# Forward pass of a recurrent, expert, convolution and retention network

A Trainium2 kernel in Tile, and a series of changes to it. Each change is traced through the code, then its result is given.

Weights stream from DRAM in `[128, 1024]` chunks on the sync queue, and `split_chunk` turns each one into an F32R high part on ScalarE and a low part on VectorE. TensorE accumulates three products per chunk in PSUM tiles of tag `ps`, and ScalarE, VectorE and GpSimd turn the results into tiles of the tags `t8`, `t4` and `t2`, each with a fixed number of slots. In the first block, generators in `self.side` place the recurrence of one head pair between the projections of the next, one piece per `step`. The expert block gathers tokens into four groups of 128, runs 16 experts in fours and scatters the sums back, and a conditional block handles groups that hold more than 128 tokens. Semaphores are generated from the tracked reads and writes of each tile, and a tile waits for a slot of its tag at its first write.

## The inputs

The reference program's inputs, by name, type and shape:

~~~text
x: float32 [1, 256, 1024]
c: float32 [1, 1024]
ctx: float32 [1, 256, 1024]
c_ctx: float32 [1024]
w_mod: float32 [1, 1024, 6144]
b_mod: float32 [1, 6144]
norm1_g: float32 [1, 1024]
norm2_g: float32 [1, 1024]
hg_w_in: float32 [1, 1024, 5120]
hg_lb_fwd: float32 [2, 1024]
hg_lb_bwd: float32 [2, 1024]
hg_gnorm: float32 [1, 128]
hg_w_out: float32 [1, 1024, 1024]
pool_w_in: float32 [0, 1024, 1024]
pool_w_grp: float32 [0, 4, 256, 256]
pool_scale: float32 [0, 1024]
pool_w_out: float32 [0, 1024, 1024]
router_w: float32 [1024, 16]
router_b: float32 [16]
moe_w_gate: float32 [1, 16, 1024, 256]
moe_w_up: float32 [1, 16, 1024, 256]
moe_w_down: float32 [1, 16, 256, 1024]
final_g: float32 [1024]
norm_mix_2: float32 [4, 1024]
norm_ffn_2: float32 [4, 1024]
ret_w_in_2: float32 [2, 1024, 6144]
ret_q_norm_2: float32 [2, 256]
ret_k_norm_2: float32 [2, 256]
ret_gn_w_2: float32 [2, 2048]
ret_gn_b_2: float32 [2, 2048]
ret_w_out_2: float32 [2, 2048, 1024]
conv_pw1_w_2: float32 [1, 1024, 2048]
conv_pw1_b_2: float32 [1, 2048]
conv_dw_w_2: float32 [1, 31, 1024]
conv_dw_b_2: float32 [1, 1024]
conv_ln_w_2: float32 [1, 1024]
conv_ln_b_2: float32 [1, 1024]
conv_pw2_w_2: float32 [1, 1024, 1024]
conv_pw2_b_2: float32 [1, 1024]
sb_w_in_2: float32 [1, 1024, 3072]
sb_q_norm_2: float32 [1, 64]
sb_k_norm_2: float32 [1, 64]
sb_w_out_2: float32 [1, 1024, 1024]
ffn_w1_2: float32 [4, 1024, 4096]
ffn_w2_2: float32 [4, 4096, 1024]
final_norm_2: float32 [1024]
~~~

## The kernel

This version passes the check below. Parts that the changes do not touch are left out, as marked.

~~~python
import math
from contextlib import ExitStack, nullcontext
import numpy as np
import concourse.bass as bass
from concourse import mybir
from concourse.masks import make_identity
F32 = mybir.dt.float32
F32R = mybir.dt.float32r
BF16 = mybir.dt.bfloat16
I32 = mybir.dt.int32
AF = mybir.ActivationFunctionType
OP = mybir.AluOpType
AX = mybir.AxisListType
D = 1024
T = 256
EPS = 1e-6
NEXP = 16
RH = 4
SBH = 16
TAPS = 31
NRAW = 5
NSPL = 5
PAD = TAPS - 1
BIG = 1e30
class Build:
    def __init__(self, tc, a, ctx, dump=None):
        self.tc, self.nc, self.a, self.dump = tc, tc.nc, a, dump
        pool = lambda **k: ctx.enter_context(tc.tile_pool(**k))
        self.cp = pool(name="cp", bufs=1)
        self.wp = pool(name="wp", bufs=NSPL)
        self.p8 = pool(name="p8", bufs=9)
        self.p4 = pool(name="p4", bufs=5)
        self.p2 = pool(name="p2", bufs=12)
        self.pt = pool(name="pt", bufs=16)
        self.pe = pool(name="pe", bufs=8)
        self.ps = pool(name="ps", bufs=8, space=bass.MemoryType.PSUM)
        self.side = []
        self.n = 0
        self.traced = 0
        self.loaded = 0
        self.used = 0
        self.raw = {}
        self.spl = {}
        self.nchunks = a["w"].shape[0]
    def nm(self, s):
        self.n += 1
        return f"{s}_{self.n}"
    def t8(self, shape, dt=F32):
        return self.p8.tile(shape, dt, tag="t8", name=self.nm("t8"))
    def t4(self, shape, dt=F32):
        return self.p4.tile(shape, dt, tag="t4", name=self.nm("t4"))
    def t2(self, shape, dt=F32):
        return self.p2.tile(shape, dt, tag="t2", name=self.nm("t2"))
    def tiny(self, shape, dt=F32):
        return self.pt.tile(shape, dt, tag="tiny", name=self.nm("tiny"))
    def psum(self, shape):
        return self.ps.tile(shape, F32, tag="ps", name=self.nm("ps"))
    def load_chunk(self):
        i = self.loaded
        r = self.wp.tile([128, 1024], F32, tag="raw", bufs=NRAW, name=f"raw_{i}")
        self.nc.sync.dma_start(r, self.a["w"][i])
        self.raw[i] = r
        self.loaded += 1
    def split_chunk(self):
        i = self.traced
        while self.loaded <= min(i + NRAW - 1, self.nchunks - 1):
            self.load_chunk()
        r = self.raw.pop(i)
        hi = self.wp.tile([128, 1024], F32R, tag="hi", name=f"whi_{i}")
        lo = self.wp.tile([128, 1024], F32R, tag="lo", name=f"wlo_{i}")
        self.nc.scalar.activation(hi, r, AF.Copy)
        self.nc.vector.tensor_sub(lo, r, hi.bitcast(F32))
        self.spl[i] = (hi, lo)
        self.traced += 1
    def chunk(self, cols):
        while self.traced <= min(self.used + NSPL - 2, self.nchunks - 1):
            self.split_chunk()
        c = self.spl.pop(self.used)
        self.used += 1
        return [t.rearrange("p (k c) -> p k c", c=cols) for t in c]
    def mm_a(self, out, w, x, ks=range(8)):
        nc = self.nc
        wh, wl = w
        for i, (ww, j) in enumerate(((wh, 0), (wl, 0), (wh, 1))):
            for k in ks:
                nc.tensor.matmul(out, ww[:, k], x[j][:, k], start=(i == 0 and k == 0), stop=(i == 2 and k == 7))
    def mm_b(self, out, w, x, tok, k0, nk, first, last):
        nc = self.nc
        wh, wl = w
        for i, (ww, j) in enumerate(((wh, 0), (wl, 0), (wh, 1))):
            for k in range(nk):
                nc.tensor.matmul(out, x[j][:, k0 + k, tok], ww[:, k], start=(first and i == 0 and k == 0),
                                 stop=(last and i == 2 and k == nk - 1))
    def tok(self, tt):
        return slice(tt * 128, (tt + 1) * 128)
    def lnexp(self):
        ins = self.nc.scalar.preload_act_table_set("natural_log_exp_and_others")
        self.tc.keep_in_program_order(ins)
        return ins
    def after(self, ins):
        return self.tc.issue_after(ins.ins)
    def step(self):
        for g in list(self.side):
            if next(g, StopIteration) is StopIteration:
                self.side.remove(g)
    def flush(self):
        while self.side:
            self.step()
    def proj_part(self, xs, pt, cs):
        for c in cs:
            w = self.chunk(512)
            for i, x in enumerate(xs):
                for tt in range(2):
                    self.mm_b(pt[2 * i + tt], w, x, self.tok(tt), 2 * c, 2, c == 0, c == 3)
    def proj_tok(self, xs, evac, pt=None):
        if pt is None:
            pt = [self.psum([128, 512]) for _ in range(2 * len(xs))]
            self.proj_part(xs, pt, range(4))
        for i in range(len(xs)):
            for tt in range(2):
                evac(i, tt, pt[2 * i + tt])
        self.step()
    def proj_feat(self, x):
        p = self.psum([128, 2, 256])
        for mt in range(2):
            self.mm_a(p[:, mt], self.chunk(128), x)
        return p
    def new_acc(self):
        return [[self.psum([128, 512]) for _ in range(2)] for _ in range(2)]
    def out_chunks(self, srcs, acc, first=True, last=True, hold=0, done=None, step=(), tmajor=False):
        n = len(srcs)
        ws = []
        for c in range(n):
            ws.append(self.chunk(1024))
            if c < n - hold:
                for tt in range(2):
                    for half in range(2):
                        self.out_mm(acc, ws[c], srcs[c], tt, half, first and c == 0, last and c == n - 1)
            if c in step:
                self.step()
        order = [(tt, half) for tt in range(2) for half in range(2)]
        for tt, half in order if tmajor else sorted(order, key=lambda o: o[1]):
            for c in range(n - hold, n):
                self.out_mm(acc, ws[c], srcs[c], tt, half, first and c == 0, last and c == n - 1)
            if done is not None:
                with self.tc.high_priority(400):
                    done(tt, half)
    def out_mm(self, acc, w, src, tt, half, first, last):
        (xh, xl), k = src
        self.mm_b(acc[tt][half], [t[:, :, half * 512:(half + 1) * 512] for t in w], (xh, xl), self.tok(tt), k, 1, first, last)
    def hilo(self, src, shape=None, hi=None, lo=None):
        hi_ = hi if hi is not None else self.t8(shape, F32R)
        lo_ = lo if lo is not None else self.t8(shape, F32R)
        self.nc.scalar.activation(hi_, src, AF.Copy)
        self.nc.vector.tensor_sub(lo_, src, hi_.bitcast(F32))
        return hi_, lo_
    def consts(self):
        nc, a, cp = self.nc, self.a, self.cp
        def c(name, shape, dt=F32):
            return cp.tile(shape, dt, tag=name, name=name)
# ... lines 161 to 178 left out
    def late_consts(self):
        nc, a, cp = self.nc, self.a, self.cp
        for n, shape, dt in (("tri", [128, 192], I32), ("trig", [128, 2, 256], F32), ("negu", [128, 2, 128], F32),
                             ("blk", [128, 128], F32), ("dmask", [128, 32], F32), ("mbias", [128, 384], F32), ("sort", [128, 2, 128], F32)):
            t = cp.tile(shape, dt, tag=n, name=n)
            nc.sync.dma_start(t, a[n])
            setattr(self, n, t)
        self.rw = cp.tile([128, 8, 32], F32, tag="rw", name="rw")
        nc.gpsimd.memset(self.rw, 0.0)
        nc.gpsimd.dma_start(self.rw[:, :, 0:16], a["rw"])
        self.rb = cp.tile([128, 16], F32, tag="rb", name="rb")
        nc.gpsimd.dma_start(self.rb, a["rb"].partition_broadcast(128).rearrange("p a d -> p (a d)"))
        self.ones1 = cp.tile([128, 128], F32, tag="ones1", name="ones1")
        nc.gpsimd.memset(self.ones1, 1.0)
    def col(self, name):
        o, n = COLS[name]
        return self.colv[:, o:o + n]
    def bcast_row(self, i):
        t = self.t4([128, 1024])
        self.nc.gpsimd.dma_start(t, self.a["rows"][i:i + 1].partition_broadcast(128).rearrange("p a d -> p (a d)"))
        return t
    def rpow(self, e):
        r = self.tiny([128, e.shape[1]])
        self.nc.gpsimd.tensor_tensor(r, e, self.mhalf[:, :e.shape[1]], op=OP.pow)
        return r
    def sq_half(self, src, ms, h):
        junk = self.t2([128, 512])
        self.nc.scalar.activation(junk, src[:, h * 512:(h + 1) * 512], AF.Square, scale=1.0 / 32, accum_out=ms[:, h:h + 1])
# ... lines 207 to 216 left out
    def norm_rstd(self, src):
        return self.rpow(self.mean_sq(src))
    def transposes(self, src, k0, n=4):
        pt = self.psum([128, n, 128])
        for k in range(n):
            self.nc.tensor.transpose(pt[:, k], src[:, (k0 + k) * 128:(k0 + k + 1) * 128], self.ident)
        return pt
    def mods(self):
        g = self.mods_gen()
        while True:
            try:
                next(g)
            except StopIteration as e:
                return e.value
    def load_mod(self):
        i = self.mloaded
        if i >= self.a["wm"].shape[0]:
            return
        t = self.t8([128, 4, 512])
        self.nc.sync.dma_start(t, self.a["wm"][i])
        self.mraw.append(t)
        self.mloaded += 1
    def mods_gen(self):
        nc = self.nc
        p = self.psum([128, 512])
        for g in range(2):
            if not self.mraw:
                self.load_mod()
            w = self.mraw.pop(0)
            for k in range(4):
                nc.tensor.matmul(p[32 * k:32 * k + 32], self.c2[:, 4 * g + k], w[:, k], start=(g == 0), stop=(g == 1),
                                 tile_position=(0, 32 * k))
            yield True
            if not self.mraw:
                self.load_mod()
        r = self.t2([128, 512])
        nc.scalar.activation(r, p, AF.Copy)
        yield True
        return r
    def mod_cols(self, r, dst, bcol, h):
        nc = self.nc
        pt = self.psum([128, 4, 2])
        for k in range(4):
            nc.tensor.matmul(pt[:, k], r[:, k * 128:(k + 1) * 128], self.sel2, start=True, stop=True)
        nc.vector.tensor_add(dst[:, 4 * h:4 * h + 4], pt, bcol[:, 4 * h:4 * h + 4].unsqueeze(2).to_broadcast([128, 4, 2]))
    def mod_scale(self, A, g, h):
        s = slice(4 * h, 4 * h + 4)
        self.nc.vector.scalar_tensor_tensor(A[:, s], A[:, s], 1.0, g[:, s].unsqueeze(2).to_broadcast([128, 4, 2]), op0=OP.add, op1=OP.mult)
    def mod_bcast(self, r, dst, brow, h):
        nc = self.nc
        s = slice(h * 512, (h + 1) * 512)
        if h == 0:
            nc.gpsimd.dma_start(dst, self.a["rows"][brow:brow + 1].partition_broadcast(128).rearrange("p a d -> p (a d)"))
        p = self.psum([128, 512])
        nc.tensor.matmul(p, self.sel4, r, start=True, stop=True)
        nc.vector.tensor_add(dst[:, s], p, dst[:, s])
    def later(self, fn, lag=1):
        def g():
            for _ in range(lag):
                yield
            fn()
        self.side.append(g())
    def first_mods(self):
# ... lines 280 to 283 left out
        self.c2 = cp.tile([128, 8, 32], F32, tag="c2", name="c2")
# ... lines 285 to 300 left out
    def modulate(self, xt, A, B, i, hl, half):
        nc = self.nc
        hi, lo = hl
        for h in (2 * half, 2 * half + 1):
            for k in (2 * h, 2 * h + 1):
                nc.vector.tensor_scalar(xt[:, k], xt[:, k], A[:, k, i:i + 1], B[:, k, i:i + 1], op0=OP.mult, op1=OP.add)
            s = slice(2 * h, 2 * h + 2)
            self.hilo(xt[:, s], hi=hi[:, s], lo=lo[:, s])
    def block_one(self):
        nc, cp = self.nc, self.cp
        self.first_mods()
        B1 = cp.tile([128, 8, 2], F32, tag="B1", name="B1")
        A1 = cp.tile([128, 8, 2], F32, tag="A1", name="A1")
# ... lines 314 to 347 left out
    def hgrn(self, hc, hl):
        nc, cp = self.nc, self.cp
        lb = cp.tile([128, 2, 8], F32, tag="lb", name="lb")
        oml = cp.tile([128, 2, 8], F32, tag="oml", name="oml")
# ... lines 352 to 356 left out
        smask = cp.tile([128, 576], BF16, tag="smask", name="smask")
        nc.vector.memset(smask, 1.0)
        nc.vector.memset(smask.rearrange("p (a b) -> p a b", b=64)[:, :, 0:1], 0.0)
        ones = cp.tile([128, 256], BF16, tag="ones", name="ones")
# ... lines 361 to 363 left out
        for cb in range(2):
            cs = slice(cb * 512, (cb + 1) * 512)
            def ev(i, tt, p):
                if i == 0:
                    nc.scalar.activation(vc[:, tt, cs], p, AF.Copy)
                else:
                    nc.vector.tensor_copy(vl[:, tt, cs], p)
            self.proj_tok([hc, hl], ev, None if cb else self.vpt)
        gs = {}
        def gproj(pr):
            g = self.t2([128, 2, 256])
            p = self.proj_feat(hl)
            with self.after(self.last_exp):
                nc.scalar.activation(g, p, AF.Sigmoid)
            nc.vector.scalar_tensor_tensor(g, p, self.col("gnorm"), g, op0=OP.mult, op1=OP.mult)
            gs[pr] = g
            self.step()
        yh = self.t8([128, 8, 256], F32R)
        yl = self.t8([128, 8, 256], F32R)
        self.A2 = cp.tile([128, 8, 2], F32, tag="A2", name="A2")
        self.B2 = cp.tile([128, 8, 2], F32, tag="B2", name="B2")
        g1 = self.t4([128, 1024])
        bm = self.col("bmod")
        def a2(r, h):
            self.mod_cols(r, self.A2, bm[:, 32:40], h)
            self.mod_scale(self.A2, self.col("norm2"), h)
        def mod_seq():
            for h in range(2):
                r = yield from self.mods_gen()
                self.later(lambda r=r, h=h: self.mod_bcast(r, g1, 0, h))
            for h in range(2):
                r = yield from self.mods_gen()
                self.later(lambda r=r, h=h: self.mod_cols(r, self.B2, bm[:, 24:32], h))
        self.modg = mod_seq()
        for pr in range(4):
            if pr:
                gproj(pr - 1)
            self.hgrn_pair(pr, hc, hl, vc, vl, gs, yh, yl, lb, oml, smask, ones)
        assert next(self.modg, None) is None
        r = self.mods()
        self.later(lambda r=r: a2(r, 0))
        self.step()
        gproj(3)
        r2 = self.mods()
        self.later(lambda: a2(r2, 1), 2)
        self.step()
        self.g2 = self.t4([128, 1024])
        for h in range(2):
            r = self.mods()
            self.later(lambda r=r, h=h: self.mod_bcast(r, self.g2, 1, h), 2)
            self.step()
        self.step()
        acc = self.new_acc()
        uh = self.t8([128, 8, 256], F32R)
        ul = self.t8([128, 8, 256], F32R)
        self.xr = []
        ms = [self.tiny([128, 2]) for _ in range(2)]
        def done(tt, h):
            s = slice(h * 512, (h + 1) * 512)
            ks = slice(4 * h, 4 * h + 4)
            xt = self.x[:, tt, s]
            nc.vector.tensor_mul(acc[tt][h], acc[tt][h], g1[:, s])
            nc.vector.tensor_add(xt, acc[tt][h], xt)
            self.hilo(self.transposes(xt, 0), hi=uh[:, ks, self.tok(tt)], lo=ul[:, ks, self.tok(tt)])
            self.sq_half(self.x[:, tt], ms[tt], h)
            if h == 1:
                self.xr.append(self.norm_rstd(ms[tt]))
        self.router_prep()
        srcs = [((yh, yl), k) for k in range(8)]
        self.out_chunks(srcs[:4], acc, last=False, step=(0, 1, 2, 3))
        self.flush()
        self.out_chunks(srcs[4:], acc, first=False, hold=4, done=done, tmajor=True)
        self.u = (uh, ul)
    def router_prep(self):
        nc, cp = self.nc, self.cp
        v = nc.vector
        p = self.psum([128, 1])
        for k in range(8):
            o = 32 * (k % 4)
            nc.tensor.matmul(p[o:o + 32], self.rw[:, k], self.B2[:, k, 0:1], start=(k < 4), stop=(k > 3), tile_position=(0, o))
        cb = self.t2([128, 128])
        v.tensor_copy(cb, p.to_broadcast([128, 128]))
        q = self.psum([128, 16])
        nc.tensor.matmul(q, cb, self.sel16, start=True, stop=True)
        self.rc = cp.tile([128, 16], F32, tag="rc", name="rc")
        v.tensor_copy(self.rc, q)
        v.tensor_mul(self.rw, self.rw, self.A2[:, :, 0:1].to_broadcast([128, 8, 32]))
    def hgrn_pair(self, pr, hc, hl, vc, vl, gs, yh, yl, lb, oml, smask, ones):
        nc = self.nc
        heads = (2 * pr, 2 * pr + 1)
        gate = lambda: self.after(self.last_exp) if pr else nullcontext()
        pq = self.proj_feat(hl)
        q = self.t2([128, 2, 256])
        with gate():
            nc.scalar.activation(q, pq, AF.Sigmoid)
        nc.vector.tensor_mul(q, pq, q)
        self.step()
        dirs = []
        for d in range(2):
            f = self.t4([128, 2, 2, 256])
            kk = self.t4([128, 2, 2, 256])
            for mt in range(2):
                if mt:
                    self.step()
                next(self.modg, None)
                pz = self.psum([128, 2, 256])
                w = self.chunk(128)
                for i, x in enumerate((hc, hl)):
                    self.mm_a(pz[:, i], w, x)
                h = heads[mt]
                with gate():
                    nc.scalar.activation(f[:, :, mt], pz, AF.Sigmoid)
                    nc.scalar.activation(kk[:, :, mt], pz, AF.Sigmoid, scale=-1.0)
                nc.vector.tensor_scalar(f[:, :, mt], f[:, :, mt], oml[:, d, h:h + 1], lb[:, d, h:h + 1], op0=OP.mult, op1=OP.add)
                nc.scalar.activation(kk[:, :, mt], kk[:, :, mt], AF.Copy, scale=oml[:, d, h:h + 1])
            dirs.append((f, kk))
            if d == 1:
                self.side.append(self.hgrn_side(pr, heads, q, dirs, vc, vl, gs, yh, yl, smask, ones))
            self.step()
    def hgrn_prep(self, d, q, f, kk, smask, ones):
        nc = self.nc
        nc.scalar.activation(f, f, AF.Ln)
        R = self.t2([128, 2, 256])
        cum = self.t2([128, 2, 256])
        cf = cum.rearrange("p a b -> p (a b)")
        ll = f[:, 1].rearrange("p m t -> p (m t)")
        for i in range(2):
            o, z = (R[:, i, ::-1], f[:, 0, i, ::-1]) if d == 0 else (R[:, i], f[:, 0, i])
            nc.vector.tensor_tensor_scan(o, ones, z, 0.0, op0=OP.mult, op1=OP.add)
        if d == 0:
            nc.vector.tensor_tensor_scan(cf, smask[:, 0:512], ll, 0.0, op0=OP.mult, op1=OP.add)
        else:
            nc.vector.tensor_tensor_scan(cf[:, ::-1], smask[:, 1:513][:, ::-1], ll[:, ::-1], 0.0, op0=OP.mult, op1=OP.add)
        kc = self.t2([128, 2, 256])
        if d == 0:
            nc.scalar.activation(kc[:, :, 0:255], R[:, :, 1:256], AF.Exp)
            nc.vector.memset(kc[:, :, 255:256], 1.0)
        else:
            nc.scalar.activation(kc[:, :, 1:256], R[:, :, 0:255], AF.Exp)
            nc.vector.memset(kc[:, :, 0:1], 1.0)
        nc.gpsimd.tensor_mul(kc, kc, kk[:, 0])
        c3 = cf.rearrange("p (c b) -> p c b", b=64)
        ri, li = (31, 63) if d == 0 else (32, 0)
        dd = self.t2([128, 8, 64])
        nc.vector.tensor_sub(dd, c3, c3[:, :, ri:ri + 1].to_broadcast([128, 8, 64]))
        d4 = self.t2([128, 8, 64])
        nc.vector.tensor_sub(d4, c3[:, :, li:li + 1].to_broadcast([128, 8, 64]), c3)
        q3 = q.rearrange("p a (c b) -> p (a c) b", b=64)
        k3 = kk[:, 1]
        aq = self.t2([128, 8, 64])
        ak = dd.rearrange("p (a c) b -> p a (c b)", a=2)
        nc.scalar.activation(aq, dd, AF.Exp)
        nc.scalar.activation(ak, ak, AF.Exp, scale=-1.0)
        nc.vector.tensor_mul(aq, aq, q3)
        nc.vector.tensor_mul(ak, ak, k3)
        nc.scalar.activation(cum, cum, AF.Exp)
        el = self.tiny([128, 8])
        nc.vector.tensor_copy(el, c3[:, :, li])
        self.last_exp = nc.scalar.activation(d4, d4, AF.Exp)
        nc.vector.tensor_mul(cum, cum, q)
        kt = d4.rearrange("p (a c) b -> p a (c b)", a=2)
        nc.vector.tensor_mul(kt, kt, k3)
        return kc, aq, ak, cum, kt, el
    def hgrn_side(self, pr, heads, q, dirs, vc, vl, gs, yh, yl, smask, ones):
        nc = self.nc
        with self.after(self.lnexp()):
            res = [self.hgrn_prep(d, q, *dirs[d], smask, ones) for d in range(2)]
        yield
        yield
        yield
        Pt = {}
        for tt in range(2):
            pS = self.psum([128, 2, 192])
            for i in range(2):
                for d in range(2):
# ... lines 539 to 543 left out
                    if d == 0:
                        nc.tensor.matmul(pS[0:64, i, 0:64], akf[:, ca], aq[:, ca], start=True, stop=True)
                        nc.tensor.matmul(pS[64:128, i, 64:128], akf[:, cb], aq[:, cb], start=True, stop=True)
                        nc.tensor.matmul(pS[0:64, i, 64:128], ktf[:, ca], qtf[:, cb], start=True, stop=True)
                    else:
                        nc.tensor.matmul(pS[64:128, i, 0:64], ktf[:, cb], qtf[:, ca], start=True, stop=True)
                        nc.tensor.matmul(pS[0:64, i, 128:192], akf[:, ca], aq[:, ca], start=True, stop=True)
                        nc.tensor.matmul(pS[64:128, i, 128:192], akf[:, cb], aq[:, cb], start=True, stop=True)
            P = self.t2([128, 2, 192])
            nc.gpsimd.memset(P, 0.0)
            for i in range(2):
                nc.vector.copy_predicated(P[:, i], self.tri, pS[:, i])
# ... lines 556 to 558 left out
        S = {}
# ... lines 560 to 579 left out
        for d in range(2):
# ... lines 581 to 595 left out
            S[d] = St
        yield
        po = self.psum([128, 2, 2, 128])
        for tt in range(2):
            for i, h in enumerate(heads):
                hs = slice(h * 128, (h + 1) * 128)
                nc.tensor.matmul(po[:, tt, i], Pt[tt][:, i, 0:128], vl[:, tt, hs], start=True, stop=False)
                nc.tensor.matmul(po[:, tt, i], res[0][3][:, i, self.tok(tt)], S[0][:, tt, i], start=False, stop=False)
                nc.tensor.matmul(po[:, tt, i], res[1][3][:, i, self.tok(tt)], S[1][:, 1 - tt, i], start=False, stop=True)
        pof = po.rearrange("p t i d -> p (t i) d")
        sq = self.t2([128, 4, 128])
# ... lines 607 to 610 left out
        r = self.rpow(e)
        nc.vector.tensor_mul(sq, pof, r.unsqueeze(2).to_broadcast([128, 4, 128]))
        yield
        pt = self.psum([128, 2, 256])
        for i in range(2):
            for tt in range(2):
                nc.tensor.transpose(pt[:, i, self.tok(tt)], sq[:, 2 * tt + i], self.ident)
        s = slice(2 * pr, 2 * pr + 2)
        y = self.t2([128, 2, 256])
        nc.vector.tensor_mul(y, pt, gs[pr])
        self.hilo(y, hi=yh[:, s], lo=yl[:, s])
    def moe(self):
        nc, cp = self.nc, self.cp
        v = nc.vector
        base = self.used
        u = self.u
        pl = self.psum([128, 256])
        for j in range(2):
            for k in range(8):
                o = 32 * (k % 4)
                nc.tensor.matmul(pl[o:o + 32], self.rw[:, k], u[j][:, k].bitcast(F32), start=(j == 0 and k < 4), stop=(j == 1 and k > 3),
                                 tile_position=(0, o))
        g2 = self.g2
        self.fgB = self.bcast_row(ROW["final"])
        self.fwB = self.bcast_row(ROW["mix0"])
        nc.gpsimd.tensor_mul(self.fwB, self.fwB, self.fgB)
        self.xg = [self.t8([128, 2, 1024], F32R) for _ in range(2)]
        with self.tc.high_priority(300):
            wt, oh = self.moe_router(pl)
        for tt in range(2):
            xs = self.t4([128, 1024])
            v.tensor_scalar(xs, self.x[:, tt], self.xr[tt][:, 0:1], None, op0=OP.mult)
            self.hilo(xs, hi=self.xg[0][:, tt], lo=self.xg[1][:, tt])
        pr = self.psum([128, 8])
        oh8 = oh.rearrange("p t g -> p (t g)")
        nc.tensor.matmul(pr, self.sort[:, 0], oh8, start=True, stop=False)
        nc.tensor.matmul(pr[:, 4:8], self.ones1, oh[:, 0], start=False, stop=True)
        pm = cp.tile([128, 8], F32, tag="pm", name="pm")
        v.scalar_tensor_tensor(pm, pr, 1.0, oh8, op0=OP.add, op1=OP.mult)
        G = self.t4([128, 8, 128], F32R)
        v.tensor_tensor(G, self.sort[:, 1].unsqueeze(1).to_broadcast([128, 8, 128]), pm.unsqueeze(2).to_broadcast([128, 8, 128]), op=OP.is_equal)
        pc = self.psum([128, 4])
        for tt in range(2):
# ... lines 654 to 657 left out
        mxi = cp.tile([128, 1], I32, tag="mxi", name="mxi")
# ... lines 659 to 664 left out
        cw = cp.tile([128, 16], F32, tag="cw", name="cw")
        v.tensor_copy(cw, pg)
        S = self.t8([128, 4, 256], F32R)
        def transpose_g():
            for q in range(2):
                p = self.psum([128, 2, 256])
                for g in range(2):
                    for tt in range(2):
                        nc.tensor.transpose(p[:, g, self.tok(tt)], G[:, 4 * tt + 2 * q + g].bitcast(F32), self.ident)
                nc.scalar.activation(S[:, 2 * q:2 * q + 2], p, AF.Copy)
        tk = None
        def scatter(b, y, tt, half):
            s = slice(half * 512, (half + 1) * 512)
            for j in range(2):
                nc.tensor.matmul(tk[tt][half], S[:, b, self.tok(tt)], y[j][:, s], start=(b == 0 and j == 0), stop=(b == 3 and j == 1))
        def split_y(acc, y, half):
            s = slice(half * 512, (half + 1) * 512)
            self.hilo(acc[half], hi=y[0][:, s], lo=y[1][:, s])
        def down(aT, acc, e, halves, ws):
            for half in halves:
                s = slice(half * 512, (half + 1) * 512)
                for kt in range(2):
                    wh, wl = ws[kt]
                    for i, (ww, j) in enumerate(((wh, 0), (wl, 0), (wh, 1))):
                        nc.tensor.matmul(acc[half], aT[j][:, kt], ww[:, 0, s], start=(e % 4 == 0 and kt == 0 and i == 0),
                                         stop=(e % 4 == 3 and kt == 1 and i == 2))
        def turn(a):
            pt = self.psum([128, 2, 128])
            for k in range(2):
                nc.tensor.transpose(pt[:, k], a[:, k * 128:(k + 1) * 128], self.ident)
            aT = (self.t2([128, 2, 128], F32R), self.t2([128, 2, 128], F32R))
            self.hilo(pt, hi=aT[0], lo=aT[1])
            return aT
        a = None
        acc = None
        y = None
        for e in range(NEXP):
            b = e // 4
            p = self.psum([128, 512])
            for c in range(4):
                self.mm_b(p, self.chunk(512), (xg[0][c // 2], xg[1][c // 2]), self.tok(b), 2 * c % 4, 2, c == 0, c == 3)
                if c == 1 and a is not None:
                    aT = turn(a)
            if e == 0:
                transpose_g()
            if a is not None:
                if e % 4 == 1:
                    acc = [self.psum([128, 512]) for _ in range(2)]
                down(aT, acc, e - 1, range(2), [self.chunk(1024) for _ in range(2)])
            sg = self.t2([128, 256])
            nc.scalar.activation(sg, p[:, 0:256], AF.Silu)
            a = self.t2([128, 256])
            v.scalar_tensor_tensor(a, p[:, 256:512], cw[:, e:e + 1], sg, op0=OP.mult, op1=OP.mult)
            if y is not None:
                if tk is None:
                    tk = self.new_acc()
                for tt in range(2):
                    for half in range(2):
                        scatter(b - 1, y, tt, half)
                y = None
            if e % 4 == 0 and e:
                y = (self.t4([128, 1024], F32R), self.t4([128, 1024], F32R))
                for half in range(2):
                    split_y(acc, y, half)
            if e == 0:
                with self.tc.If(most > 128):
                    self.moe_rest(base, wt, pm)
                gf = self.t4([128, 1024])
                nc.gpsimd.tensor_mul(gf, g2, self.fwB)
                xf = self.t8([128, 2, 1024])
                for tt in range(2):
                    nc.gpsimd.tensor_mul(xf[:, tt], self.x[:, tt], self.fwB)
        aT = turn(a)
        ws = [self.chunk(1024) for _ in range(2)]
        y = (self.t4([128, 1024], F32R), self.t4([128, 1024], F32R))
        for half in range(2):
            down(aT, acc, NEXP - 1, [half], ws)
            split_y(acc, y, half)
        self.hn = (self.t8([128, 8, 256], F32R), self.t8([128, 8, 256], F32R))
# ... lines 744 to 755 left out
        for half in range(2):
            s = slice(half * 512, (half + 1) * 512)
            for tt in range(2):
                v.tensor_mul(tk[tt][half], tk[tt][half], g2[:, s])
                v.tensor_add(self.x[:, tt, s], tk[tt][half], self.x[:, tt, s])
        for tt in range(2):
# ... lines 762 to 764 left out
            for h in range(2):
                s = slice(h * 512, (h + 1) * 512)
                v.scalar_tensor_tensor(xt[:, s], xt[:, s], r2[:, 0:1], self.fgB[:, s], op0=OP.mult, op1=OP.mult)
            e3 = self.mean_sq(xt)
            e = self.ecol()
            v.tensor_mul(e, e2, e3)
            self.en.append(e)
    def moe_gather(self, G):
# ... lines 773 to 776 left out
        for k in range(8):
            p = self.psum([128, 512])
            for tt in range(2):
                for j in range(2):
                    nc.tensor.matmul(p, src[j][:, tt, k * 128:(k + 1) * 128], Gt[:, tt], start=(tt == 0 and j == 0), stop=(tt == 1 and j == 1))
            t = self.t2([128, 512])
            A, B = self.A2[:, k, 0:1], self.B2[:, k, 0:1]
            if k % 2:
                nc.vector.tensor_scalar(t, p, A, B, op0=OP.mult, op1=OP.add)
            else:
                nc.scalar.activation(t, p, AF.Identity, scale=A, bias=B)
            self.hilo(t, hi=xg[0][k // 4][:, k % 4], lo=xg[1][k // 4][:, k % 4])
        return xg
    def moe_rest(self, base, wt, pm):
        nc = self.nc
        v = nc.vector
        w = self.a["w"]
        h2 = self.t8([128, 8, 256])
        ov = self.tiny([128, 2])
        v.tensor_reduce(ov, pm.rearrange("p (t g) -> p t g", t=2), axis=AX.X, op=OP.max)
        v.tensor_scalar(ov, ov, 128.5, None, op0=OP.is_gt)
        acc = self.new_acc()
        p = [self.psum([128, 512]) for _ in range(2)]
        pt = self.psum([128, 2, 128])
        wb = [self.t4([128, 2, 512]) for _ in range(2)]
        sg = self.t2([128, 256])
        aT = self.t2([128, 2, 128])
        cw = self.tiny([128, 1])
        n = 0
        for k in range(8):
            pk = p[k % 2][:, 0:256]
            for tt in range(2):
                for j in range(2):
                    nc.tensor.matmul(pk[:, self.tok(tt)], self.xg[j][:, tt, k * 128:(k + 1) * 128].bitcast(F32), self.ident, start=(j == 0), stop=(j == 1))
            v.tensor_scalar(h2[:, k], pk, self.A2[:, k, 0:1], self.B2[:, k, 0:1], op0=OP.mult, op1=OP.add)
        def load(i):
            nonlocal n
            t = wb[n % 2]
            n += 1
            nc.sync.dma_start(t.rearrange("p k c -> p (k c)"), w[base + i])
            return t
        for e in range(NEXP):
            gu = 4 + 6 * (e - 1) if e else 0
            for q in range(4):
                t = load(gu + q)
                for tt in range(2):
                    for k in range(2):
                        nc.tensor.matmul(p[tt], h2[:, 2 * q + k, self.tok(tt)], t[:, k], start=(q == 0 and k == 0), stop=(q == 3 and k == 1))
            wd = [load((8 + 6 * e if e < NEXP - 1 else 94) + k) for k in range(2)]
            for tt in range(2):
                nc.scalar.activation(sg, p[tt][:, 0:256], AF.Silu)
                v.tensor_mul(cw, wt[:, tt, e:e + 1], ov[:, tt:tt + 1])
                v.scalar_tensor_tensor(sg, p[tt][:, 256:512], cw[:, 0:1], sg, op0=OP.mult, op1=OP.mult)
                for k in range(2):
                    nc.tensor.transpose(pt[:, k], sg[:, k * 128:(k + 1) * 128], self.ident)
                nc.scalar.activation(aT, pt, AF.Copy)
                for half in range(2):
                    for k in range(2):
                        nc.tensor.matmul(acc[tt][half], aT[:, k], wd[k][:, half], start=(e == 0 and k == 0),
                                         stop=(e == NEXP - 1 and k == 1))
        for tt in range(2):
            for half in range(2):
                s = slice(half * 512, (half + 1) * 512)
                v.tensor_mul(acc[tt][half], acc[tt][half], self.g2[:, s])
                v.tensor_add(self.x[:, tt, s], acc[tt][half], self.x[:, tt, s])
    def moe_router(self, pl):
        nc, cp = self.nc, self.cp
        v = nc.vector
        lg = self.t2([128, 256])
        nc.scalar.activation(lg, pl, AF.Copy)
        plt = self.psum([128, 2, 16])
        for tt in range(2):
            nc.tensor.matmul(plt[:, tt], lg[:, self.tok(tt)], self.sel16, start=True, stop=True)
        s = self.tiny([128, 2, 16])
        for tt in range(2):
            v.scalar_tensor_tensor(s[:, tt], plt[:, tt], self.xr[tt][:, 0:1], self.rc, op0=OP.mult, op1=OP.add)
        nc.scalar.activation(s, s, AF.Sigmoid)
        sel = self.tiny([128, 2, 16])
        v.tensor_add(sel, s, self.rb.unsqueeze(1).to_broadcast([128, 2, 16]))
        s4 = sel.rearrange("p t (g j) -> p (t g) j", j=4)
        w8 = self.t2([128, 8, 8])
# ... lines 858 to 878 left out
        for i in range(4):
            si = s4[:, :, i:i + 1]
            if i < 3:
                v.tensor_tensor(cn[:, i, :, i + 1:4], si.to_broadcast([128, 8, 3 - i]), s4[:, :, i + 1:4], op=OP.is_ge)
            if i > 0:
                v.tensor_tensor(cn[:, i, :, 0:i], si.to_broadcast([128, 8, i]), s4[:, :, 0:i], op=OP.is_gt)
        v.tensor_add(cn[:, 0:2], cn[:, 0:2], cn[:, 2:4])
        v.tensor_add(cn[:, 0], cn[:, 0], cn[:, 1])
        mk = self.tiny([128, 8, 4])
        v.tensor_scalar(mk, cn[:, 0], 2.0, None, op0=OP.is_lt)
        v.tensor_mul(mk, mk, oh.rearrange("p t g -> p (t g)").unsqueeze(2).to_broadcast([128, 8, 4]))
        wt = cp.tile([128, 2, 16], F32, tag="wt", name="wt")
        v.tensor_mul(wt, s, mk.rearrange("p (t g) j -> p t (g j)", t=2))
        dn = self.tiny([128, 2])
        v.tensor_reduce(dn, wt, axis=AX.X, op=OP.add)
        rd = self.tiny([128, 2])
        v.reciprocal(rd, dn)
        v.tensor_mul(wt, wt, rd.unsqueeze(2).to_broadcast([128, 2, 16]))
        return wt, oh
    def ecol(self):
        return self.pe.tile([128, 1], F32, tag="ecol", name=self.nm("ecol"))
    def feat(self, tt, h, wB, hn):
        nc = self.nc
        s = slice(h * 512, (h + 1) * 512)
        xs = self.t2([128, 512])
        nc.vector.tensor_mul(xs, self.x[:, tt, s], wB[:, s])
        self.feat_t(tt, h, xs, hn)
    def feat_t(self, tt, h, xs, hn):
        ks = slice(4 * h, 4 * h + 4)
        pt = self.transposes(xs, 0)
        self.hilo(pt, hi=hn[0][:, ks, self.tok(tt)], lo=hn[1][:, ks, self.tok(tt)])
    def boundary(self, acc, rowname, scale=None):
        wB = self.bcast_row(ROW[rowname])
        hn = (self.t8([128, 8, 256], F32R), self.t8([128, 8, 256], F32R))
        en = []
        ms = [self.tiny([128, 2]) for _ in range(2)]
        def done(tt, h):
            xt = self.x[:, tt]
            self.residual(acc, tt, h, scale)
            self.feat(tt, h, wB, hn)
            self.sq_half(xt, ms[tt], h)
            if h == 1:
                e = self.ecol()
                self.nc.vector.tensor_scalar(e, ms[tt][:, 0:1], ms[tt][:, 1:2], EPS, op0=OP.add, op1=OP.add)
                en.append(e)
        return (hn, en), done
    def residual(self, acc, tt, h, scale):
        s = slice(h * 512, (h + 1) * 512)
        xt = self.x[:, tt, s]
        if scale is None:
            self.nc.vector.tensor_add(xt, acc[tt][h], xt)
        else:
            self.nc.vector.scalar_tensor_tensor(xt, acc[tt][h], scale[tt][:, 0:1], xt, op0=OP.mult, op1=OP.add)
    def last(self, acc, rowname, scale):
        nc = self.nc
        wB = self.bcast_row(ROW[rowname])
        def done(tt, h):
            self.residual(acc, tt, h, scale)
            if h == 0:
# ... lines 938 to 945 left out
        return None, done
    def ffn(self, hin, rowname, final=False):
        nc = self.nc
        hn, en = hin
# ... lines 950 to 982 left out
    def first4(self, hn):
        ps = [self.psum([128, 256]) for _ in range(4)]
        ws = [self.chunk(128) for _ in range(4)]
        for ks in (range(0, 4), range(4, 8)):
            for p, w in zip(ps, ws):
                self.mm_a(p, w, hn, ks)
        return ps
    def rcols(self, en):
        out = []
        for tt in range(2):
            r = self.ecol()
            self.nc.gpsimd.tensor_tensor(r, en[tt], self.mhalf[:, 0:1], op=OP.pow)
            out.append(r)
        return out
# ... lines 997 to 1018 left out
    def ret_rot(self, p, tb, out, eb):
# ... lines 1020 to 1022 left out
        A = self.t2([128, 2, 256])
        B = self.t2([128, 2, 256])
# ... lines 1025 to 1038 left out
    def ret_head(self, h, j, pq, pk_fn, tabs, v, dm, yw, eb):
# ... lines 1040 to 1050 left out
        P = self.t2([128, 384])
# ... lines 1052 to 1085 left out
            def ev(i, tt, p):
                nc.scalar.activation(v[cb // 2][:, tt, (cb % 2) * 512:(cb % 2 + 1) * 512], p, AF.Copy, scale=rc[tt][:, 0:1])
# ... lines 1088 to 1104 left out
        def gev(c, pg):
            sg = self.t2([128, 2, 256])
            nc.vector.tensor_mul(sg, pg, rb.unsqueeze(1).to_broadcast([128, 2, 256]))
            nc.scalar.activation(sg, sg, AF.Silu)
            i = 2 * c
            s = slice(i % 8, i % 8 + 2)
            nc.vector.tensor_mul(sg, sg, yw[i // 8][:, s])
            self.hilo(sg, hi=uh[i // 8][:, s], lo=ul[i // 8][:, s])
# ... lines 1113 to 1149 left out
        def mk(f):
            w4 = self.t4([128, 8, 4, 32])
            nc.vector.tensor_mul(w4.rearrange("p q g m -> p (q g) m"), self.dmask.unsqueeze(1).to_broadcast([128, 32, 32]),
                                 w4c[:, f].rearrange("p q g -> p (q g)").unsqueeze(2).to_broadcast([128, 32, 32]))
            return w4
# ... lines 1155 to 1275 left out
            def ev(i, tt, p):
                nc.scalar.activation(v[:, tt, cb * 512:(cb + 1) * 512], p, AF.Copy, scale=rc[tt][:, 0:1])
# ... lines 1278 to 1316 left out
ROWS = ["g1", "g2", "final", "mix0", "ffn0", "mix1", "ffn1", "pw2b", "mix2", "ffn2", "mix3", "ffn3", "last"]
ROW = {n: i for i, n in enumerate(ROWS)}
COLS = {}
# ... lines 1320 to 1325 left out
def _pack_a(w):
    c = w.shape[1]
    return w.reshape(8, 128, c // 128, 128).transpose(2, 1, 0, 3).reshape(c // 128, 128, 1024)
def _pack_b(w):
    k, c = w.shape
    return w.reshape(k // 256, 2, 128, c // 512, 512).transpose(3, 0, 2, 1, 4).reshape(-1, 128, 1024)
def _pack_o(w):
    return w.reshape(-1, 128, 1024)
# ... lines 1334 to 1352 left out
    def ret(j):
        w = i["ret_w_in_2"][j]
        out.append(_pack_b(w[:, 2 * D:4 * D]))
        q, k, g = _pack_a(w[:, 0:D]), _pack_a(w[:, D:2 * D]), _pack_a(w[:, 4 * D:])
        for h in range(RH):
            out.extend([q[2 * h:2 * h + 2], k[2 * h:2 * h + 2]])
        out.append(g)
        out.append(_pack_o(i["ret_w_out_2"][j]))
    def ffn(l):
        w1, w2 = _pack_a(i["ffn_w1_2"][l]), _pack_o(i["ffn_w2_2"][l])
        for j in range(9):
            if j < 8:
                out.append(w1[4 * j:4 * j + 4])
            if j > 0:
                out.append(w2[4 * j - 4:4 * j])
# ... lines 1368 to 1449 left out
def kernel(**inputs):
# ... lines 1451 to 1456 left out
    for n, v in arrays.items():
        feed[f"in_{n}_dram"] = v
        a[n] = nc.dram_tensor(f"in_{n}_dram", v.shape, mybir.dt.from_np(v.dtype), kind="ExternalInput").ap()
    a["scr"] = nc.dram_tensor("scr", (8, 128, 288), F32).ap()
    a["out"] = nc.dram_tensor("out_0_dram", (T, D), F32, kind="ExternalOutput").ap()
# ... lines 1462 to 1466 left out
~~~

## The check

Each version is built for the chip and then run in the instruction-level simulator with its race detector on. The run must end, and the outputs must be finite and agree with the reference within bounds. A version can fail by a data race (a PSUM bank conflict among them), a semaphore race, a deadlock, NaN or inf, wrong values, a read of memory that it has not written, or a refusal by the build. The simulator fills memory that was never written with NaN and refuses most reads of bytes that still belong to an earlier tile. Tile gives a tile its slot at its first write; tiles of one tag take their slots in the order in which the code first writes them, while other ready work may be reordered; a deadlock over slots is found when the kernel is built.

## Change 1, to the kernel above

~~~diff
--- before.py
+++ after.py
@@ -19,7 +19,7 @@
 SBH = 16
 TAPS = 31
 NRAW = 5
-NSPL = 5
+NSPL = 4
 PAD = TAPS - 1
 BIG = 1e30
 class Build:
@@ -30,7 +30,7 @@
         self.wp = pool(name="wp", bufs=NSPL)
         self.p8 = pool(name="p8", bufs=9)
         self.p4 = pool(name="p4", bufs=5)
-        self.p2 = pool(name="p2", bufs=12)
+        self.p2 = pool(name="p2", bufs=16)
         self.pt = pool(name="pt", bufs=16)
         self.pe = pool(name="pe", bufs=8)
         self.ps = pool(name="ps", bufs=8, space=bass.MemoryType.PSUM)
@@ -448,6 +448,8 @@
         self.rc = cp.tile([128, 16], F32, tag="rc", name="rc")
         v.tensor_copy(self.rc, q)
         v.tensor_mul(self.rw, self.rw, self.A2[:, :, 0:1].to_broadcast([128, 8, 32]))
+        self.rwhl = [cp.tile([128, 8, 32], F32R, tag=n, name=n) for n in ("rwh", "rwl")]
+        self.hilo(self.rw, hi=self.rwhl[0], lo=self.rwhl[1])
     def hgrn_pair(self, pr, hc, hl, vc, vl, gs, yh, yl, lb, oml, smask, ones):
         nc = self.nc
         heads = (2 * pr, 2 * pr + 1)
@@ -625,10 +627,10 @@
         base = self.used
         u = self.u
         pl = self.psum([128, 256])
-        for j in range(2):
+        for i, (ww, j) in enumerate(((0, 0), (1, 0), (0, 1))):
             for k in range(8):
                 o = 32 * (k % 4)
-                nc.tensor.matmul(pl[o:o + 32], self.rw[:, k], u[j][:, k].bitcast(F32), start=(j == 0 and k < 4), stop=(j == 1 and k > 3),
+                nc.tensor.matmul(pl[o:o + 32], self.rwhl[ww][:, k], u[j][:, k], start=(i == 0 and k < 4), stop=(i == 2 and k > 3),
                                  tile_position=(0, o))
         g2 = self.g2
         self.fgB = self.bcast_row(ROW["final"])
@@ -726,7 +728,7 @@
                 y = (self.t4([128, 1024], F32R), self.t4([128, 1024], F32R))
                 for half in range(2):
                     split_y(acc, y, half)
-            if e == 0:
+            if e == 4:
                 with self.tc.If(most > 128):
                     self.moe_rest(base, wt, pm)
                 gf = self.t4([128, 1024])
@@ -798,7 +800,7 @@
         acc = self.new_acc()
         p = [self.psum([128, 512]) for _ in range(2)]
         pt = self.psum([128, 2, 128])
-        wb = [self.t4([128, 2, 512]) for _ in range(2)]
+        wb = [self.t8([128, 2, 1024]) for _ in range(2)]
         sg = self.t2([128, 256])
         aT = self.t2([128, 2, 128])
         cw = self.tiny([128, 1])
@@ -813,16 +815,16 @@
             nonlocal n
             t = wb[n % 2]
             n += 1
-            nc.sync.dma_start(t.rearrange("p k c -> p (k c)"), w[base + i])
+            nc.sync.dma_start(t, w[base + i:base + i + 2].rearrange("c p f -> p c f"))
             return t
         for e in range(NEXP):
             gu = 4 + 6 * (e - 1) if e else 0
-            for q in range(4):
-                t = load(gu + q)
+            for q in range(2):
+                t = load(gu + 2 * q).rearrange("p c (k f) -> p (c k) f", k=2)
                 for tt in range(2):
-                    for k in range(2):
-                        nc.tensor.matmul(p[tt], h2[:, 2 * q + k, self.tok(tt)], t[:, k], start=(q == 0 and k == 0), stop=(q == 3 and k == 1))
-            wd = [load((8 + 6 * e if e < NEXP - 1 else 94) + k) for k in range(2)]
+                    for k in range(4):
+                        nc.tensor.matmul(p[tt], h2[:, 4 * q + k, self.tok(tt)], t[:, k], start=(q == 0 and k == 0), stop=(q == 1 and k == 3))
+            t = load(8 + 6 * e if e < NEXP - 1 else 94)
             for tt in range(2):
                 nc.scalar.activation(sg, p[tt][:, 0:256], AF.Silu)
                 v.tensor_mul(cw, wt[:, tt, e:e + 1], ov[:, tt:tt + 1])
@@ -832,7 +834,7 @@
                 nc.scalar.activation(aT, pt, AF.Copy)
                 for half in range(2):
                     for k in range(2):
-                        nc.tensor.matmul(acc[tt][half], aT[:, k], wd[k][:, half], start=(e == 0 and k == 0),
+                        nc.tensor.matmul(acc[tt][half], aT[:, k], t[:, k, half * 512:(half + 1) * 512], start=(e == 0 and k == 0),
                                          stop=(e == NEXP - 1 and k == 1))
         for tt in range(2):
             for half in range(2):
~~~

The change resizes the weight-split and `p2` pools, feeds the router matmuls from an F32R `rwhl` pair, moves the conditional `moe_rest` to `e == 4`, and loads its weights in pairs into `t8` tiles. Two things are to be checked: whether F32R operands are legal for the `pl` matmuls at `tile_position=(0, o)`, and whether `h2` and both `wb` tiles find `t8` slots at `e == 4`.

`hilo` writes `rwhl` from `self.rw` as two F32R tiles in `cp`, and `u` is F32R already, so both operands of each `pl` matmul share a dtype. The stationary slice has 32 columns and `pl[o:o + 32]` starts at partition `o`, the match of output and tile position that the Trainium skill's TensorE page requires. Each quadrant opens at `i == 0`, `k < 4` and receives six matmuls. No `t8` slot is taken here.

The body under `with self.tc.If(most > 128):` is scheduled as one unit and first writes three `t8` tiles: `h2` and two `wb`. The tag has nine slots. At `e == 4` seven are held: two by `self.xg`, four by the gathered `xg` tiles of four 512-column blocks, one by `S`. Two remain.

`self.xg` has its last reader inside the block. `xg` is read by `mm_b` up to `e == 15`, and `S` by `scatter` from `e == 5`. After the block, both of these write `ps` tiles whose first writes come after the block's own seven. The block waits for a third slot, and every holder waits for the block.

Verdict: it deadlocks.

Result: the version deadlocked.

~~~text
DeadlockException: Deadlock detected!
Tile t8_410_3831 (needed by I-3830, BassTileConditionalBlock from kernel.py::732) is waiting for a slot of tag 't8' of pool 'p8' (bufs=9); only 7 of that tag's slots are held (by t8_335_3245, t8_336_3246, t8_354_3315, t8_355_3316, t8_356_3317, t8_357_3318, t8_376_3420), but this control-flow block can't start until as many are free as its body uses.
Tile t4_424_4519 (needed by I-4520, InstTensorTensor from kernel.py::735) is waiting for a slot of tag 't4' of pool 'p4' (bufs=5); all of that tag's slots are held by t4_286_2892, t4_333_3240, t4_334_3242, t4_408_3824, t4_409_3825.
Tile whi_80_4558 (needed by I-4560, InstActivation from kernel.py::71) is waiting for a slot of tag 'hi' of pool 'wp' (bufs=4); all of that tag's slots are held by whi_76_3798, whi_77_3804, whi_78_4527, whi_79_4539.
[cut]
~~~

## Change 2, to the kernel above

~~~diff
--- before.py
+++ after.py
@@ -394,19 +394,17 @@
             for h in range(2):
                 r = yield from self.mods_gen()
                 self.later(lambda r=r, h=h: self.mod_cols(r, self.B2, bm[:, 24:32], h))
+            for h in range(2):
+                r = yield from self.mods_gen()
+                self.later(lambda r=r, h=h: a2(r, h))
         self.modg = mod_seq()
         for pr in range(4):
             if pr:
                 gproj(pr - 1)
             self.hgrn_pair(pr, hc, hl, vc, vl, gs, yh, yl, lb, oml, smask, ones)
-        assert next(self.modg, None) is None
-        r = self.mods()
-        self.later(lambda r=r: a2(r, 0))
-        self.step()
+        while next(self.modg, None) is not None:
+            self.step()
         gproj(3)
-        r2 = self.mods()
-        self.later(lambda: a2(r2, 1), 2)
-        self.step()
         self.g2 = self.t4([128, 1024])
         for h in range(2):
             r = self.mods()
~~~

The change moves both `a2` modulation projections into `mod_seq`, and after the last pair drains `self.modg` in a loop that steps the side work. Two things are to be checked: whether both `a2` calls have run before `router_prep` reads `self.A2`, and whether the `t2` and `ps` tiles that `mods_gen` takes among the `hgrn_side` tiles get slots without a circular wait.

`mods_gen` yields three times, so the six calls in `mod_seq` give 18 yields. The four pairs call `next(self.modg, None)` 16 times, and the sixteenth registers `a2(r, 0)`. The loop steps after yields 17 and 18, and its last `next` registers `a2(r, 1)`. With `lag=1` a function runs at the second step after registration: `a2(r, 0)` in the loop's first step, `a2(r, 1)` in the `h == 0` step of the `self.g2` loop. `router_prep` comes after both, and the dependency on `self.A2` orders its read.

The fifth `r`, written at call 15, lives across pair 3's two `hgrn_prep` calls. Those keep ten `t2` tiles; with `q` and `r` that makes 12 of 12. Call 12, unchanged, writes an `r` that lives across pair 2's calls, where earlier side work stands at the same resume, so this set fits.

The loop's first step reads the fifth `r` before the sixth is written. At `gproj(3)` ten tiles, `g` and the sixth `r` make 12 again. The step in `gproj(3)` then resumes the side work at `pS` and `P`, where the kernel above holds the same ten tiles, `g` and `r2`; `mods_gen` reads no side tile, so no circle forms.

Verdict: it passes the check.

Result: the version passed the check.

## Change 3, to the kernel above

~~~diff
--- before.py
+++ after.py
@@ -19,7 +19,7 @@
 SBH = 16
 TAPS = 31
 NRAW = 5
-NSPL = 5
+NSPL = 4
 PAD = TAPS - 1
 BIG = 1e30
 class Build:
@@ -30,7 +30,7 @@
         self.wp = pool(name="wp", bufs=NSPL)
         self.p8 = pool(name="p8", bufs=9)
         self.p4 = pool(name="p4", bufs=5)
-        self.p2 = pool(name="p2", bufs=12)
+        self.p2 = pool(name="p2", bufs=16)
         self.pt = pool(name="pt", bufs=16)
         self.pe = pool(name="pe", bufs=8)
         self.ps = pool(name="ps", bufs=8, space=bass.MemoryType.PSUM)
@@ -448,6 +448,8 @@
         self.rc = cp.tile([128, 16], F32, tag="rc", name="rc")
         v.tensor_copy(self.rc, q)
         v.tensor_mul(self.rw, self.rw, self.A2[:, :, 0:1].to_broadcast([128, 8, 32]))
+        self.rwhl = [cp.tile([128, 8, 32], F32R, tag=n, name=n) for n in ("rwh", "rwl")]
+        self.hilo(self.rw, hi=self.rwhl[0], lo=self.rwhl[1])
     def hgrn_pair(self, pr, hc, hl, vc, vl, gs, yh, yl, lb, oml, smask, ones):
         nc = self.nc
         heads = (2 * pr, 2 * pr + 1)
@@ -726,7 +728,7 @@
                 y = (self.t4([128, 1024], F32R), self.t4([128, 1024], F32R))
                 for half in range(2):
                     split_y(acc, y, half)
-            if e == 0:
+            if e == 4:
                 with self.tc.If(most > 128):
                     self.moe_rest(base, wt, pm)
                 gf = self.t4([128, 1024])
@@ -798,7 +800,7 @@
         acc = self.new_acc()
         p = [self.psum([128, 512]) for _ in range(2)]
         pt = self.psum([128, 2, 128])
-        wb = [self.t4([128, 2, 512]) for _ in range(2)]
+        wb = [self.t8([128, 2, 1024]) for _ in range(2)]
         sg = self.t2([128, 256])
         aT = self.t2([128, 2, 128])
         cw = self.tiny([128, 1])
@@ -813,16 +815,16 @@
             nonlocal n
             t = wb[n % 2]
             n += 1
-            nc.sync.dma_start(t.rearrange("p k c -> p (k c)"), w[base + i])
+            nc.sync.dma_start(t, w[base + i:base + i + 2].rearrange("c p f -> p c f"))
             return t
         for e in range(NEXP):
             gu = 4 + 6 * (e - 1) if e else 0
-            for q in range(4):
-                t = load(gu + q)
+            for q in range(2):
+                t = load(gu + 2 * q).rearrange("p c (k f) -> p (c k) f", k=2)
                 for tt in range(2):
-                    for k in range(2):
-                        nc.tensor.matmul(p[tt], h2[:, 2 * q + k, self.tok(tt)], t[:, k], start=(q == 0 and k == 0), stop=(q == 3 and k == 1))
-            wd = [load((8 + 6 * e if e < NEXP - 1 else 94) + k) for k in range(2)]
+                    for k in range(4):
+                        nc.tensor.matmul(p[tt], h2[:, 4 * q + k, self.tok(tt)], t[:, k], start=(q == 0 and k == 0), stop=(q == 1 and k == 3))
+            t = load(8 + 6 * e if e < NEXP - 1 else 94)
             for tt in range(2):
                 nc.scalar.activation(sg, p[tt][:, 0:256], AF.Silu)
                 v.tensor_mul(cw, wt[:, tt, e:e + 1], ov[:, tt:tt + 1])
@@ -832,7 +834,7 @@
                 nc.scalar.activation(aT, pt, AF.Copy)
                 for half in range(2):
                     for k in range(2):
-                        nc.tensor.matmul(acc[tt][half], aT[:, k], wd[k][:, half], start=(e == 0 and k == 0),
+                        nc.tensor.matmul(acc[tt][half], aT[:, k], t[:, k, half * 512:(half + 1) * 512], start=(e == 0 and k == 0),
                                          stop=(e == NEXP - 1 and k == 1))
         for tt in range(2):
             for half in range(2):
~~~

The change sets `NSPL` to 4 and `p2` to 16 buffers, adds an `rwhl` split of `rw`, moves the conditional `moe_rest` to `e == 4`, and loads its weights in pairs into `t8` tiles. Two things are to be checked: whether four held chunks in `out_chunks` and `first4` fit the `hi` and `lo` slots, and whether `h2` and both `wb` tiles find `t8` slots at `e == 4`.

The tags `hi` and `lo` take `bufs=NSPL`, four slots each. `first4` collects four chunks in `ws` before its first matmul, and `out_chunks` on `srcs[4:]` with `hold=4` does the same. By the end of the fourth `chunk` call, splits for two later chunks have been traced too, since the loop runs to `self.used + NSPL - 2`. Those splits wait for a slot, but the matmuls on the four held chunks need no later split, so they run and free the slots. Four chunks fit four slots.

The conditional body starts as one unit and now first writes three `t8` tiles, `h2` and both `wb`, out of nine slots. At `e == 4` the live ones are `self.xg` (two), the gathered `xg` (two halves in each of two parts, four) and `S` (one). Nine minus seven leaves two.

None of the seven can go first. `self.xg` is read by the body itself. The later reads of `xg` by `mm_b` and of `S` by `scatter` write `ps` tiles, and the body's `acc`, `p` and `pt` precede those in `ps` order. The block needs a slot that only the block itself or work behind it can release.

Verdict: it deadlocks.

Result: the version deadlocked.

~~~text
DeadlockException: Deadlock detected!
Tile t8_410_3823 (needed by I-3822, BassTileConditionalBlock from kernel.py::732) is waiting for a slot of tag 't8' of pool 'p8' (bufs=9); only 7 of that tag's slots are held (by t8_335_3237, t8_336_3238, t8_354_3307, t8_355_3308, t8_356_3309, t8_357_3310, t8_376_3412), but this control-flow block can't start until as many are free as its body uses.
Tile t4_424_4511 (needed by I-4512, InstTensorTensor from kernel.py::735) is waiting for a slot of tag 't4' of pool 'p4' (bufs=5); all of that tag's slots are held by t4_286_2892, t4_333_3232, t4_334_3234, t4_408_3816, t4_409_3817.
Tile whi_80_4550 (needed by I-4552, InstActivation from kernel.py::71) is waiting for a slot of tag 'hi' of pool 'wp' (bufs=4); all of that tag's slots are held by whi_76_3790, whi_77_3796, whi_78_4519, whi_79_4531.
[cut]
~~~
